# A change to a kernel

A Trainium2 kernel in raw Bass. Each change is traced through the code before it is run; then its result is given, and at the end why.

## The inputs

From the reference program:

~~~python
D_MODEL = 1024
BATCH = 1
SEQ = 512
DEPTH = 1
HEAD_DIM = 64
ROPE_THETA = 10000.0
RMS_EPS = 1e-6
NEG_INF = -1e30
Q_BLOCK = 64
A_HEADS = 8
IDX_HEADS = 8
IDX_DIM = 32
DSA_TOPK_MAX = 256
B_HEADS = 8
B_KV_HEADS = 2
B_GROUP = B_HEADS // B_KV_HEADS
CMP_LEN = 32
CMP_STRIDE = 16
CMP_HIDDEN = 128
SLC_LEN = 64
SLC_TOPN = 16
WINDOW = 512
N_GROUPS = 4
EXPERTS_PER_GROUP = 8
N_EXPERTS = N_GROUPS * EXPERTS_PER_GROUP
TOP_K_INNER = 2
D_EXPERT = 256
MOE_BLOCK = 256
IN_SPLITS = (A_HEADS * HEAD_DIM, HEAD_DIM, HEAD_DIM, IDX_HEADS * IDX_DIM, IDX_DIM, IDX_HEADS,
             B_HEADS * HEAD_DIM, 6 * B_KV_HEADS * HEAD_DIM, 3 * B_HEADS, D_MODEL, D_MODEL)
IN_WIDTH = sum(IN_SPLITS)
SPLIT_POINTS = tuple(int(v) for v in np.cumsum(IN_SPLITS)[:-1])
DEPTH_2 = 2
MIX_WIDTH = D_MODEL
ATT_WIDTH = MIX_WIDTH // 2
FOURIER_WIDTH = MIX_WIDTH - ATT_WIDTH
N_HEADS = 8
HEAD_DIM_2 = ATT_WIDTH // (2 * N_HEADS)
V_HEAD_DIM = 2 * HEAD_DIM_2
N_FGROUPS = 4
Q_BLOCK_2 = 128
def setup_inputs(seed=0):
    out = dict(first_inputs(seed))
    for name, value in second_inputs(seed + 1).items():
        if name != "x":
            out[name + "_2"] = value
    return out
def setup_inputs(seed=0):
    import zlib
    import numpy as np
    out = dict(_drawn_inputs(seed))
    spreads = {}
    factors = {'pe_k': 8.0,
     'b_group': 8.0,
     'b_expert': 8.0,
     'norm_final': 2.699,
     'ln_in_g_2': 5.126,
     'ln_in_b_2': 3.022,
     'subln_g_2': 38.45,
     'b_f_2': 34.529,
     'ln1_g_2': 3.953,
     'ln1_b_2': 3.587,
     'ln2_g_2': 3.871,
     'ln2_b_2': 10.131}
    for name, (base, spread) in spreads.items():
        noise = np.random.default_rng([zlib.crc32(name.encode()), seed]).standard_normal(out[name].shape)
        drawn = base * np.exp(spread * noise) if base else spread * noise
        out[name] = jnp.asarray(drawn.astype(out[name].dtype))
    for name, factor in factors.items():
        out[name] = (out[name] * factor).astype(out[name].dtype)
    return out
~~~

## The kernel

This version passes the check below. Parts that the changes do not touch are left out, as marked.

~~~python
from contextlib import ExitStack
import math
import numpy as np
import concourse.bass as bass
from concourse import mybir
F32 = mybir.dt.float32
F32R = mybir.dt.float32r
I32 = mybir.dt.int32
U32 = mybir.dt.uint32
ALU = mybir.AluOpType
ACT = mybir.ActivationFunctionType
AX = mybir.AxisListType.X
P = 128
S = 512
D = 1024
NT = S // P
# ... lines 17 to 19 left out
NEXP = 32
# ... lines 21 to 26 left out
ALPHA = (2.0 * 2) ** 0.25
RAW = 4
HL = 3
class Queue:
# ... lines 31 to 38 left out
    def wait(self, *toks):
        for t in toks:
            if t is None:
                continue
            if isinstance(t, list):
                self.wait(*t)
            elif self.seen.get(t[0], 0) < t[1]:
                self.seen[t[0]] = t[1]
                self.put(lambda e, t=t: e.wait_ge(t[0], t[1]))
    def do(self, fn, *toks):
        self.wait(*toks)
        self.n += 1
        self.loose = False
        sem = self.sem
        self.put(lambda e: fn(e).then_inc(sem, 1))
        return (sem, self.n)
    def go(self, fn, *toks):
        self.wait(*toks)
        self.loose = True
        self.put(fn)
    def last(self):
        assert not self.loose
        return (self.sem, self.n) if self.n else None
# ... lines 62 to 64 left out
def dma(q, slot, out, in_, *toks):
    q.wait(*toks)
    slot.n += 16
    q.eng.dma_start(out, in_).then_inc(slot.key, 16)
    return (slot.key, slot.n)
# ... lines 70 to 74 left out
        self.pos, self.top = 0, 0
# ... lines 76 to 88 left out
    def f(self, *dims):
        return self.place(F32, *dims)
    def r(self, *dims):
        return self.place(F32R, *dims)
def build_program(nc, io):
    ctx = ExitStack()
    with ctx:
        semnames = []
        def newsem(name):
            semnames.append(name)
            return ctx.enter_context(nc.semaphore("s_" + name))
        V, A, T = Queue(nc.vector, "V"), Queue(nc.scalar, "A"), Queue(nc.tensor, "T")
        G, Y = Queue(nc.gpsimd, "G"), Queue(nc.sync, "Y")
        slots = {}
        def slot(name):
            if name not in slots:
                slots[name] = Slot(newsem("d_" + name))
            return slots[name]
        M = Memory(nc)
        ti = M.place(I32, 96)
        bank = [ctx.enter_context(nc.psum_tensor(f"b{i}", [P, 512], F32)) for i in range(8)]
        pf = [None] * 8
        H2 = nc.dram_tensor("s_h2", [S, D], F32).ap()
        GT = nc.dram_tensor("s_gt", [16, P, S], F32).ap()
        TB = nc.dram_tensor("s_tb", [P * TCOLS, 4], I32).ap()
        Y2 = nc.dram_tensor("s_y2", [2 * S, D], F32).ap()
        def phase(name):
            ends = [q.last() for q in (V, A, T, G)]
            for q in (V, A, T, G):
                q.wait(*[t for t in ends if t and t[0] != q.sem], q.last())
                q.sem, q.n = newsem(f"{q.name}_{name}"), 0
            return ends
        def fr(ap):
            return ap.bitcast(F32)
        phase("init")
        ident = M.f(P)
        zeros = M.f(256)
        mneg = M.f(4)
        eps = M.f(4)
# ... lines 128 to 140 left out
        t_ident = G.do(lambda e: e.affine_select(out=ident, in_=ident, compare_op=ALU.not_equal, fill=1.0, base=0,
                                                 pattern=[[-1, P]], channel_multiplier=1), z0)
# ... lines 143 to 147 left out
        t_eps = G.do(lambda e: e.memset(eps[:, 0:1], -0.5), t_mneg)
        chunks = []
# ... lines 150 to 193 left out
        W = Stream()
# ... lines 195 to 221 left out
        def mm3(b, pairs, start, stop, *toks):
            (xh, xl), (yh, yl) = pairs
            T.wait(*toks)
            T.go(lambda e: e.matmul(b, xh, yh, start=start, stop=False, skip_group_check=True))
            T.go(lambda e: e.matmul(b, xh, yl, start=False, stop=False, skip_group_check=True))
            return T.do(lambda e: e.matmul(b, xl, yh, start=False, stop=stop, skip_group_check=True))
        def gemm_tok(xhi, xlo, kt, ks, width, nblocks, banks, evac, xready, hook=None):
            for j in range(nblocks):
                bs = banks[j % len(banks)]
                for s in range(kt // ks):
                    hi, lo, ready = W.use()
                    for kk in range(ks):
                        k = s * ks + kk
                        for t in range(NT):
                            sl = slice(t * P, t * P + P)
# ... lines 237 to 243 left out
        def gemm_feat(xhi, xlo, kt, banks, fdone, xready, hook=None):
            for s in range(kt // 4):
                hi, lo, ready = W.use()
                for kk in range(4):
                    k = s * 4 + kk
                    for f in range(2):
                        sl = slice(f * P, f * P + P)
                        tk = mm3(bank[banks[f]][:, :], ((hi[:, kk, sl], lo[:, kk, sl]), (xhi[:, k, :], xlo[:, k, :])),
                                 k == 0, k == kt - 1, ready, xready, pf[banks[f]] if k == 0 else None)
                        fdone[f] = tk
# ... lines 254 to 276 stand in the diff
        invf = M.f(32)
        posf = M.f(4)
# ... lines 279 to 282 left out
        PTC = [M.f(512) for _ in range(2)]
        BD = M.f(2, 2, 128)
        AT0 = M.pos
        TM = M.f(4, 1024)
        TM1 = M.pos
        HThi, HTlo = M.r(8, 512), M.r(8, 512)
        HT1 = M.pos
        X = M.f(4, 1024)
        XN = [PJ[:, 0, 0:1024], PJ[:, 1, 0:1024]]
# ... lines 292 to 308 stand in the diff
            dst = PJ[:, t, 448 * j:448 * j + 448]
            if t % 2:
                return V.do(lambda e: e.tensor_copy(dst, b[:, 0:448]), tk)
            return A.do(lambda e: e.activation(dst, b[:, 0:448], ACT.Copy), tk)
        QA, KA, VA, QI, KI, WI, QB, KVB, GB = 0, 512, 576, 640, 896, 928, 936, 1448, 2216
        RTr = [RT[:, i, :].rearrange("p (t d) -> p t d", t=4) for i in range(12)]
        WK = [M.f(3, 512)]
        tp = dma(A, slot("pos"), ti[:, 0:4], io["c_pos"])
# ... lines 317 to 325 left out
        for which, dst, off, add in (("sin", 2, 0.0, 0.0), ("cos", 3, 0.25, math.pi / 2)):
# ... lines 327 to 343 left out
        def rope(E, src, dst, nh, half, cs, sn, tm, *toks):
# ... lines 345 to 351 left out
            for i, (x, y) in enumerate(((x1, c), (x2, s), (x1, s), (x2, c))):
                tk = E.do(lambda e, i=i, x=x, y=y: e.tensor_tensor(tmp[i], x, y, ALU.mult), *toks)
# ... lines 354 to 361 left out
        RL = [TM[:, 2, 0:512], TM[:, 3, 0:512], TM[:, 2, 512:1024], TM[:, 3, 512:1024]]
        rlf = [t_qi] * 4
        AC = WK[0]
        def stack_steps(res, src, n, nrow, b, tmp, tmpfree, out, outfree, mcol, *toks):
            di, d, td = doubled(src, n, nrow // n, *toks)
            yield
            T.wait(pf[b], t_ident, td)
# ... lines 369 to 383 left out
        _, tk_ki = stack(PJ[:, :, KI:KI + 32], 32, 96, 0, hI[0], None, kI, None, 2, t_ki, tproj)
# ... lines 385 to 411 left out
        WA = {qt: AC[:, qt - 1, 0:(qt + 1) * P] for qt in (1, 2, 3)}
        WB = {qt: TM[:, qt - 1, 0:(qt + 1) * P] for qt in (1, 2, 3)}
# ... lines 414 to 428 left out
        GS = [M.f(512) for _ in range(4)]
        gsf = [None] * 4
        W.limit = 20 + 16
        n = 0
        for fp in range(8):
            bs = [(0, 1), (2, 3), (4, 5), (6, 7)][fp % 4]
            fd = [None, None]
            gemm_feat(HThi, HTlo, 8, bs, fd, None, hook=lambda: next(steps, None))
            for f in range(2):
                i = n % 4
                ta = A.do(lambda e, i=i, b=bs[f]: e.activation(GS[i], bank[b][:, :], ACT.Sigmoid), fd[f], gsf[i])
# ... lines 440 to 442 left out
        for _ in steps:
            pass
        phase("cmp")
        for q in (A, V, G):
            q.wait(*gsf)
        M.pos = TM1
# ... lines 449 to 452 left out
        Zt = M.f(16, 64)
        hid = M.f(2, 64)
# ... lines 455 to 457 left out
        wl = [dma(A, slot("w1k"), w1v["k"].rearrange("p a (b c) -> p (a b) c", c=P), io["w1_k"].rearrange("(j p) c -> p j c", p=P)),
              dma(A, slot("w1v"), w1v["v"].rearrange("p a (b c) -> p (a b) c", c=P), io["w1_v"].rearrange("(j p) c -> p j c", p=P)),
              dma(A, slot("w2"), w2[:, 0, :], io["w2_k"]), dma(A, slot("w2"), w2[:, 1, :], io["w2_k"]), dma(A, slot("w2"), w2[:, 2, :], io["w2_v"]),
              dma(A, slot("pe"), peT[:, 0, :], io["pe_k"]), dma(A, slot("pe"), peT[:, 1, :], io["pe_v"])]
        wl = [wl[0], wl[1], wl[4], wl[6]]
        tsg = A.do(lambda e: e.activation(GNS, PJ[:, :, GB:GB + 24], ACT.Sigmoid))
        for hi_, lo_ in VE:
            for x in (hi_, lo_):
                for c in (0, 128):
# ... lines 467 to 472 stand in the diff
                b = kvh
                di, d, td = doubled(PJ[:, :, col + 64 * kvh:col + 64 * kvh + 64], 64, 2)
                T.wait(pf[b], td)
                for t in range(NT):
                    tt = T.do(lambda e, t=t, d=d, b=b: e.transpose(bank[b][:, t * P:t * P + P], d[:, t, :], ident))
                dupf[di] = tt
                x = KV2[kvh]
                V.do(lambda e, x=x, b=b: e.tensor_copy(x[0:64, :], bank[b][0:64, :]), tt, kvf[kvh])
                tv = V.do(lambda e, x=x, b=b: e.tensor_copy(x[64:128, 0:511], bank[b][64:128, 1:512]), tt)
                pf[b] = tv
                z = Zt[:, :, 32 * kvh:32 * kvh + 31]
                pe_b = lambda k: peT[:, s_, k:k + 8].unsqueeze(2).broadcast_to([P, 8, 31])
                s0 = x[:, 0:496].rearrange("p (n j two) -> p j two n", j=8, two=2)[:, :, 0, :]
                s1 = x[:, 16:512].rearrange("p (n j two) -> p j two n", j=8, two=2)[:, :, 0, :]
                V.do(lambda e, z=z, s0=s0, pb=pe_b(0): e.tensor_tensor(z[:, 0:8, :], s0, pb, ALU.add), tv, wl, zf)
                tzv = V.do(lambda e, z=z, s1=s1, pb=pe_b(8): e.tensor_tensor(z[:, 8:16, :], s1, pb, ALU.add), tv)
                kvf[kvh] = tzv
            b = 2
# ... lines 491 to 503 stand in the diff
                    w2d = w2[:, 0:2, :].rearrange("p a b -> p (a b)")
                    tt = T.do(lambda e, kvh=kvh, w2d=w2d: e.matmul(bank[5][:, 32 * kvh:32 * kvh + 31], w2d, hid[:, 0, 32 * kvh:32 * kvh + 31], start=True, stop=True,
                                                                   skip_group_check=True), ta)
                tk0 = V.do(lambda e: e.memset(kcT, 0.0))
                for kvh in range(2):
                    for r in (0, 64):
                        tkc = V.do(lambda e, kvh=kvh: e.tensor_copy(kcT[r:r + 64, kvh, r // 2:r // 2 + 31], bank[5][r:r + 64, 32 * kvh:32 * kvh + 31]), tt, tk0)
                pf[5] = tkc
            else:
                T.wait(pf[6], ta)
                for kvh in range(2):
                    tt = T.do(lambda e, kvh=kvh: e.matmul(bank[6][0:31, 64 * kvh:64 * kvh + 64], hid[:, 1, 32 * kvh:32 * kvh + 31], w2[:, 2, :], start=True, stop=True,
                                                          skip_group_check=True))
# ... lines 517 to 532 left out
        SC = TM[:, 2, :].rearrange("p (t h n) -> p t h n", t=4, h=8)
# ... lines 534 to 537 left out
        for pr in range(4):
            b = pr % 2
            T.wait(pf[b])
# ... lines 541 to 563 left out
        for kvh in range(2):
            b = kvh
            T.wait(pf[b], v)
# ... lines 567 to 577 left out
        M.pos = AT0
        PTb = [(M.r(4, 512), M.r(4, 512))]
        assert M.pos <= TM1
        M.pos = VE1
# ... lines 582 to 588 left out
        M.pos = OAB
        OA = (M.r(4, 512), M.r(4, 512))
        OB = (M.r(4, 512), M.r(4, 512))
        M.pos = ring0
# ... lines 593 to 607 left out
        def prep_kv(i):
# ... lines 609 to 613 left out
            T.wait(pf[b], td)
# ... lines 615 to 651 left out
        def pv_part(bi, kt):
            B_ = branches[bi]
# ... lines 654 to 657 left out
            T.wait(tH[4 * bi + 3])
            started = kt > 0
            if kt == 0 and (B_["first"] or B_["cmp"]):
                T.wait(pf[ob])
# ... lines 662 to 683 left out
        for i in range(NS + 10):
            k = i - 1
            if 0 <= k < NS:
                bi, qt = todo[k]
                B_ = branches[bi]
# ... lines 689 to 730 left out
            if i < NS:
                bi, qt = todo[i]
                B_ = branches[bi]
# ... lines 734 to 743 left out
                T.wait(pf[sb_], tq, kvtok[B_["kv"]])
# ... lines 745 to 749 left out
            if 0 <= k < NS:
# ... lines 751 to 753 left out
                T.wait(pf[tb_], tP[k])
                for kt in range(qt + 1):
                    ef[k % 4] = tT[k] = T.do(lambda e, kt=kt: e.transpose(bank[tb_][:, kt * P:kt * P + P], E[:, kt * P:kt * P + P], ident))
            if pv_here:
                pv_part((i - 9) // 4, (i - 9) % 4)
        phase("merge")
        M.pos = FX
        X1 = M.f(4, 1024)
        X1E = M.pos
        MThi, MTlo = M.r(8, 512), M.r(8, 512)
# ... lines 764 to 770 stand in the diff
            g = GL[i % 2]
            s_ = slot(f"gl{i % 2}")
            dma(A, s_, g[:, 0:2, :], GT[2 * i:2 * i + 2].rearrange("f p n -> p f n"), glf[i % 2])
            glt[i] = dma(A, s_, g[:, 2:4, :], GT[8 + 2 * i:10 + 2 * i].rearrange("f p n -> p f n"))
        load_gates(0)
        load_gates(1)
        for i in range(4):
# ... lines 778 to 781 left out
            for f in range(2):
                ta = V.do(lambda e, f=f, o=o, i=i: e.tensor_tensor(MM[f][:, 0, :], bank[o + f][:, :], GL[i % 2][:, f, :], ALU.mult), fa[f], glt[i])
# ... lines 784 to 788 left out
                th = V.do(lambda e, f=f, k=k: e.tensor_copy(MThi[:, k, :], MM[f][:, 0, :]), tc)
                tl = V.do(lambda e, f=f, k=k: e.tensor_tensor(MTlo[:, k, :], MM[f][:, 0, :], fr(MThi[:, k, :]), ALU.subtract), th)
# ... lines 791 to 793 left out
        tx = [dma(A, slot("x"), X1, io["x"].rearrange("(t p) n -> p t n", p=P))]
# ... lines 795 to 798 left out
        M.pos = X1E
        HThi, HTlo = M.r(8, 512), M.r(8, 512)
        XN = [M.f(1024) for _ in range(2)]
        gB = M.f(1024)
        st = M.f(16)
        scr = M.f(1024)
        wr = M.f(8, 36)
        wrh, wrl = M.r(8, 36), M.r(8, 36)
        br = M.f(36)
        tg = dma(A, slot("g"), gB, io["norm_ffn"].partition_broadcast(P))
        twr = [dma(A, slot("wr"), wr[:, :, 0:4], io["w_group"].rearrange("(k p) n -> p k n", p=P)),
# ... lines 810 to 834 stand in the diff
        UT = M.f(128)
        ON = M.f(128)
# ... lines 837 to 885 left out
        T.wait(pf[6], pf[7], v, gu, go_)
# ... lines 887 to 946 left out
        G.wait(t_fill, v)
# ... lines 948 to 969 left out
        for j in range(NOVER):
            v = V.do(lambda e, j=j: e.scalar_tensor_tensor(out=OI[:, j, 0:8], in0=OE[:, j:j + 1].to_broadcast([P, 8]), scalar=1024.0, in1=IOF[:, 0:8], op0=ALU.mult, op1=ALU.add), v)
            v = V.do(lambda e, j=j: e.scalar_tensor_tensor(out=OI[:, j, 8:10], in0=OE[:, j:j + 1].to_broadcast([P, 2]), scalar=256.0, in1=IOF[:, 8:10], op0=ALU.mult, op1=ALU.add), v)
        OIi = M.f(8, 10).bitcast(I32)
        t_oi = V.do(lambda e: e.tensor_copy(OIi[:, 0:NOVER, :], OI[:, 0:NOVER, :]), v)
        XG = [M.f(1024) for _ in range(2)]
        XT = [(M.r(8, 128), M.r(8, 128)) for _ in range(2)]
        SG = [M.f(256) for _ in range(2)]
        AT = [(M.r(2, 128), M.r(2, 128)) for _ in range(2)]
        YS = [M.f(1024) for _ in range(2)]
# ... lines 980 to 986 stand in the diff
            s_ = slot(f"xg{i}")
            G.wait(xgf[i], t_tab, t_h2)
            s_.n += 16
            G.put(lambda e: e.indirect_dma_start(XG[i], None, H2, bass.IndirectOffsetOnAxis(TAB[:, c, 0:1].bitcast(U32), 0),
                                                 bounds_check=S - 1, oob_is_err=False).then_inc(s_.key, 16))
            gtok[c] = (s_.key, s_.n)
        tyall = []
        def tokens_in(c):
            i = c % 2
            hi, lo = XT[i]
            for g in range(2):
                b = 4 + g
                T.wait(pf[b], gtok[c])
                for k in range(4):
                    tt = T.do(lambda e, k=k, g=g, b=b: e.transpose(bank[b][:, k * P:k * P + P], XG[i][:, (4 * g + k) * P:(4 * g + k + 1) * P], ident))
                pv = bank[b][:, :].rearrange("p (k n) -> p k n", k=4)
                h, l = hi[:, 4 * g:4 * g + 4, :], lo[:, 4 * g:4 * g + 4, :]
                th = A.do(lambda e, h=h, pv=pv: e.activation(h, pv, ACT.Copy), tt, xtf[i])
                tl = V.do(lambda e, h=h, l=l, pv=pv: e.tensor_tensor(l, pv, fr(h), ALU.subtract), th)
# ... lines 1006 to 1008 left out
        def expert(c, getw, xready):
            i = c % 2
            hi, lo = XT[i]
            b = i
            for s_ in range(4):
                wh, wl_, ready, done = getw()
# ... lines 1015 to 1019 left out
            ta = A.do(lambda e: e.activation(SG[i], bank[i][:, 0:256], ACT.Silu), tk, sgf[i])
# ... lines 1021 to 1024 left out
            T.wait(pf[b], tv)
# ... lines 1026 to 1047 left out
            G.wait(ty1)
            s_.n += 16
            G.put(lambda e: e.indirect_dma_start(Y2, bass.IndirectOffsetOnAxis(TAB[:, c, 1:2].bitcast(U32), 0), YS[i], None,
                                                 bounds_check=2 * S - 1, oob_is_err=False).then_inc(s_.key, 16))
# ... lines 1052 to 1073 left out
        for q in (V, A, G):
            q.wait(*ysf)
        wg_rows = io["w_gate_up"].rearrange("e k n -> (e k) n")
        wd_rows = io["w_down"].rearrange("e k n -> (e k) n")
        OW = [M.f(2, 512) for _ in range(2)]
        OWR = [(M.r(2, 512), M.r(2, 512)) for _ in range(2)]
        owf = [[None, None], [None, None]]
        now = [0]
        def over_w(j):
            s = [0]
            def get():
# ... lines 1085 to 1087 left out
                G.wait(owf[i][0], t_oi)
# ... lines 1089 to 1102 left out
                hi, lo = OWR[i]
                th = A.do(lambda e: e.activation(hi, OW[i], ACT.Copy), (sl_.key, sl_.n), owf[i][1])
                tl = V.do(lambda e: e.tensor_tensor(lo, OW[i], fr(hi), ALU.subtract), th)
                owf[i][0] = tl
                vw = lambda x: x.rearrange("p a b -> p (a b)").rearrange("p (a b) -> p a b", a=a_)
                def done(tk):
                    owf[i][1] = tk
                return vw(hi), vw(lo), [th, tl], done
            return get
# ... lines 1112 to 1117 stand in the diff
        gather(NEXP)
        gather(NEXP + 1)
        for j in range(NOVER):
            c = NEXP + j
# ... lines 1122 to 1127 left out
        for q in engines:
            q.wait(*[t for t in ends if t], *ysf)
        for q in engines:
            kept, q.kept = q.kept, None
            with q.eng.If(many[q.name] > 0):
                for fn in kept:
                    fn(q.eng)
            q.seen = seen[q.name]
# ... lines 1136 to 1187 stand in the diff
        sel8 = M.f(4, 128)
        TOE = M.f(896)
        lamb = M.f(8)
# ... lines 1191 to 1197 stand in the diff
            for hh in range(2):
                tbo = G.do(lambda e, pr=pr, hh=hh: e.memset(bdo[64 * hh:64 * hh + 64, pr, 2 * pr + hh:2 * pr + hh + 1], 1.0 / 64), G.last())
        tse = G.do(lambda e: e.memset(sel8[0:8, :, :], 1.0), tbo)
        sv = sel8[0:8, :, :].rearrange("p r (h d) -> p r h d", h=2)
        tse = G.do(lambda e: e.affine_select(out=sv, in_=sv, compare_op=ALU.is_equal, fill=0.0, base=0,
                                             pattern=[[-2, 4], [-1, 2], [0, 64]], channel_multiplier=1), tse)
        tio = G.do(lambda e: e.iota(TOE.bitcast(I32), pattern=[[-1, 896]], base=384, channel_multiplier=1))
# ... lines 1205 to 1214 stand in the diff
            tlp = dma(A, slot("lp"), LPm, io["lam_params_2"][l].partition_broadcast(P))
            tsg_ = dma(A, slot("sg"), subg[:, 0:1], io["subln_g_2"][l])
            tbf = dma(A, slot("bf"), bfc[:, 0:4], io["b_f_2"][l])
            v = V.do(lambda e: e.tensor_tensor(LPm[:, 0:4:2, :], LPm[:, 0:4:2, :], LPm[:, 1:4:2, :], ALU.mult), tlp)
            v = V.do(lambda e: e.tensor_reduce(lamb[:, 0:2], LPm[:, 0:4:2, :], AX, ALU.add), v)
            a = A.do(lambda e: e.activation(lamb[:, 2:4], lamb[:, 0:2], ACT.Exp), v)
# ... lines 1221 to 1228 stand in the diff
            wfR = (M.r(4, 128), M.r(4, 128))
            c1 = M.f(256)
            wf = M.f(4, 128)
            tc1 = dma(A, slot("c1"), c1, io["c_c128"])
            twf = dma(A, slot("wf"), wf, io["w_f_2"][l].rearrange("g c d -> c g d"))
            v = V.do(lambda e: e.tensor_copy(C1s[0], c1), tc1)
# ... lines 1235 to 1241 stand in the diff
                return V.do(lambda e: e.tensor_tensor(lo, b, fr(hi), ALU.subtract), th)
            for fp in range(2):
                fd = [None, None]
                bs = (4, 5) if fp == 0 else (6, 7)
                gemm_feat(HThi, HTlo, 8, bs, fd, tht)
# ... lines 1247 to 1250 left out
            for g in range(4):
                for t2 in range(2):
                    b = n % 4
                    n += 1
                    for tt_ in range(2):
                        t = 2 * t2 + tt_
                        sl = slice(t * P, t * P + P)
# ... lines 1258 to 1260 left out
            for cs_ in range(2):
                for s_ in range(2):
                    hi, lo, ready = W.use()
# ... lines 1264 to 1272 left out
            for g in range(4):
                tk = mm3(bank[g][:, :], ((wfR[0][:, g, :], wfR[1][:, g, :]), (uT[0][:, g, :], uT[1][:, g, :])), True, True, tu[g], twf, pf[g])
                bias = bfc[:, g:g + 1]
# ... lines 1276 to 1300 left out
            OO = M.f(4, 512)
            sm2 = M.f(4, 16)
            SQ = [QK[:, t, 0:512] for t in range(NT)]
# ... lines 1304 to 1327 left out
            def pv_part(h, kt):
# ... lines 1329 to 1331 left out
                T.wait(tH[4 * h + 3])
                if hh == 0 and kt == 0:
                    T.wait(pf[OBK])
# ... lines 1335 to 1342 left out
            for i in range(-6, NS + 9):
# ... lines 1344 to 1394 left out
                if 0 <= k < NS:
                    T.wait(pf[TBK[k % 2]], tE[k])
                    for kt in range(4):
                        ef[k % 4] = tT[k] = T.do(lambda e: e.transpose(bank[TBK[k % 2]][:, kt * P:kt * P + P], Eb[k % 4][:, 0, kt * P:kt * P + P], ident))
                part(i + 5)
                part(i + 5)
                if (i + 3) % 4 == 0 and (i + 3) // 4 < 8:
                    h = (i + 3) // 4
# ... lines 1403 to 1414 stand in the diff
                    k = k0 + kk
                    for t in range(NT):
                        sl = slice(t * P, t * P + P)
                        b = 4 + t - 4 * j
                        tk = mm3(bank[b][:, :], ((CThi[:, k, sl], CTlo[:, k, sl]), (hi[:, kk, :], lo[:, kk, :])), first and kk == 0, last and kk == 1,
                                 ready, ready_rows.get(k), pf[b] if first and kk == 0 else None)
                        if last and kk == 1:
# ... lines 1422 to 1425 left out
            for pr in range(4):
                ta = A.do(lambda e: e.activation(SQ[pr], OO[:, pr, :], ACT.Square), too)
# ... lines 1428 to 1439 left out
            for pr in range(4):
# ... lines 1441 to 1443 left out
                a = A.do(lambda e: e.activation(CThi[:, pr, :], OO[:, pr, :], ACT.Copy), v)
                rows[pr] = V.do(lambda e: e.tensor_tensor(CTlo[:, pr, :], OO[:, pr, :], fr(CThi[:, pr, :]), ALU.subtract), a)
            wo_chunk(0, 0, False, False, rows)
            wo_chunk(0, 2, False, True, rows)
            tg1 = [dma(A, slot("lg"), gB, io["ln1_g_2"][l:l + 1, :].rearrange("a n -> (a n)").partition_broadcast(P)),
# ... lines 1449 to 1467 stand in the diff
                fa, fb = [None, None], [None, None]
                gemm_feat(HThi, HTlo, 8, (o, o + 1), fa, tht)
                s2 = []
                for f in range(2):
                    k = f
                    ta = A.do(lambda e, k=k, b=o + f: e.activation(SL[k], bank[b][:, :], ACT.Silu), fa[f], slf[k])
                    pf[o + f] = ta
                    s2.append((k, ta))
                gemm_feat(HThi, HTlo, 8, (o + 2, o + 3), fb, tht)
                for f in range(2):
                    k, ta = s2[f]
                    u = UP[f]
                    tv = V.do(lambda e, k=k, b=o + 2 + f, u=u: e.tensor_tensor(u, bank[b][:, :], SL[k], ALU.mult), fb[f], ta, upf[f])
                    pf[o + 2 + f] = tv
                    slf[k] = tv
                    th = A.do(lambda e, u=u, i=i, f=f: e.activation(FAh[:, 2 * i + f, :], u, ACT.Copy), tv)
# ... lines 1484 to 1494 stand in the diff
        "w_in_2", "lam_params_2", "subln_g_2", "w_f_2", "b_f_2", "w_o_2", "ln1_g_2", "ln1_b_2", "w_gu_2", "w_down_2", "ln2_g_2",
        "ln2_b_2", "c_cos", "c_sin", "c_c128"]
def constants():
    inv = (10000.0 ** (-np.arange(32, dtype=np.float64) / 32)).astype(np.float32)
    s = np.arange(S)
    w = 2 * np.pi * ((s[:, None] * s[None, :]) % S) / S
# ... lines 1501 to 1521 left out
def kernel(**inputs):
# ... lines 1523 to 1526 left out
    io = {n: nc.dram_tensor("in_" + n, a.shape, mybir.dt.from_np(a.dtype), kind="ExternalInput").ap() for n, a in arrays.items()}
    io["out"] = nc.dram_tensor("out_y", (S, D), F32, kind="ExternalOutput").ap()
# ... lines 1529 to 1531 left out
~~~

## The check

Each version is built for the chip and then run in the instruction-level simulator with its race detector on. The run must end, and the outputs must be finite and agree with the reference within bounds. A version can fail by a data race, a semaphore race, a deadlock, NaN or inf, wrong values, a read of memory that it has not written, or a refusal by the build. The simulator fills memory that was never written with NaN and refuses most reads of bytes that still belong to an earlier tile.

## Change 1, to the kernel above

~~~diff
--- before.py
+++ after.py
@@ -254,23 +254,61 @@
                 W.used_by(tk)
                 if hook:
                     hook()
-        def turn(src, t, hi, lo, bs, *toks):
-            for g in range(2):
-                b = bs[g]
-                T.wait(pf[b], t_ident, *toks)
-                for k in range(4):
-                    tt = T.do(lambda e, k=k, g=g, b=b: e.transpose(bank[b][:, k * P:k * P + P], src[:, (4 * g + k) * P:(4 * g + k + 1) * P], ident))
-                pv = bank[b][:, :].rearrange("p (k n) -> p k n", k=4)
-                h, l = hi[:, 4 * g:4 * g + 4, t * P:t * P + P], lo[:, 4 * g:4 * g + 4, t * P:t * P + P]
-                th = A.do(lambda e, h=h, pv=pv: e.activation(h, pv, ACT.Copy), tt)
-                tl = V.do(lambda e, h=h, l=l, pv=pv: e.tensor_tensor(l, pv, fr(h), ALU.subtract), th)
-                pf[b] = tl
-            return tt, tl
-        def rms_rows(x, st, scr, toks):
-            for t in range(NT):
-                ta = A.do(lambda e, t=t: e.activation(scr, x[:, t, :], ACT.Square, accum_out=st[:, 8 + t:9 + t]), toks, A.last())
-            tv = V.do(lambda e: e.tensor_scalar(st[:, 4:8], st[:, 8:12], 1.0 / D, 1e-6, ALU.mult, ALU.add), ta)
-            return G.do(lambda e: e.tensor_tensor(st[:, 0:4], st[:, 4:8], eps[:, 0:1].to_broadcast([P, 4]), ALU.pow), tv, t_eps)
+        def skew(n, *stages):
+            for i in range(n + len(stages) - 1):
+                for k, f in enumerate(stages):
+                    if 0 <= i - k < n:
+                        f(i - k)
+        def turning(src, hi, lo, ready, done, banks=(0, 1, 2, 3)):
+            def flip(t):
+                for g in range(2):
+                    b = banks[2 * (t % 2) + g]
+                    T.wait(pf[b], t_ident, ready[t])
+                    for k in range(4):
+                        tt = T.do(lambda e: e.transpose(bank[b][:, k * P:k * P + P], src(t)[:, (4 * g + k) * P:(4 * g + k + 1) * P], ident))
+                    done[t] = (tt, None)
+            def halve(t):
+                for g in range(2):
+                    b = banks[2 * (t % 2) + g]
+                    pv = bank[b][:, :].rearrange("p (k n) -> p k n", k=4)
+                    h, l = hi[:, 4 * g:4 * g + 4, t * P:t * P + P], lo[:, 4 * g:4 * g + 4, t * P:t * P + P]
+                    th = A.do(lambda e: e.activation(h, pv, ACT.Copy), done[t][0])
+                    pf[b] = tl = V.do(lambda e: e.tensor_tensor(l, pv, fr(h), ALU.subtract), th)
+                done[t] = (done[t][0], tl)
+            return flip, halve
+        def rms_stages(x, st, scr, ready, rs):
+            sqd = [None] * NT
+            def square(t):
+                sqd[t] = A.do(lambda e: e.activation(scr, x[:, t, :], ACT.Square, accum_out=st[:, 8 + t:9 + t]), ready[t], A.last())
+            def root(t):
+                tv = V.do(lambda e: e.tensor_scalar(st[:, 4 + t:5 + t], st[:, 8 + t:9 + t], 1.0 / D, 1e-6, ALU.mult, ALU.add), sqd[t])
+                rs[t] = G.do(lambda e: e.tensor_tensor(st[:, t:t + 1], st[:, 4 + t:5 + t], eps[:, 0:1], ALU.pow), tv, t_eps)
+            return square, root
+        def ln_stages(x, gb, bb, ln, ready, gtoks, out, half0=False):
+            bn = ln[:, 0:48].rearrange("p (t s w) -> p t s w", t=4, s=2)
+            mv = ln[:, 48:56].rearrange("p (t w) -> p t w", t=4)
+            rs, nm = ln[:, 56:60], ln[:, 60:64]
+            tk = {}
+            def stats(t):
+                v = None
+                for s_ in ((1,) if half0 else (0, 1)):
+                    v = V.do(lambda e: e.bn_stats(bn[:, t, s_, :], x[:, t, 512 * s_:512 * s_ + 512]), ready[t])
+                v = V.do(lambda e: e.bn_aggr(mv[:, t, :], bn[:, t, :, :].rearrange("p s w -> p (s w)")), v)
+                v = V.do(lambda e: e.tensor_scalar(nm[:, t:t + 1], mv[:, t, 1:2], 1e-5, None, ALU.add), v)
+                tk[t] = G.do(lambda e: e.tensor_tensor(rs[:, t:t + 1], nm[:, t:t + 1], eps[:, 0:1], ALU.pow), v, t_eps)
+            def apply(t):
+                v = V.do(lambda e: e.tensor_scalar(nm[:, t:t + 1], mv[:, t, 0:1], rs[:, t:t + 1], -1.0, ALU.mult, ALU.mult), tk[t])
+                tk[t] = A.do(lambda e: e.activation(x[:, t, :], x[:, t, :], ACT.Identity, bias=nm[:, t:t + 1], scale=rs[:, t:t + 1]), v)
+            def gain(t):
+                tk[t] = V.do(lambda e: e.tensor_tensor(x[:, t, :], x[:, t, :], gb, ALU.mult), tk[t], gtoks)
+            def offset(t):
+                g = G.do(lambda e: e.tensor_tensor(x[:, t, 0:384], x[:, t, 0:384], bb[:, 0:384], ALU.add), tk[t], gtoks)
+                v = V.do(lambda e: e.tensor_tensor(x[:, t, 384:1024], x[:, t, 384:1024], bb[:, 384:1024], ALU.add), tk[t])
+                out[t] = [g, v]
+            return stats, apply, gain, offset
+        def ln_half0(x, ln, t, tok):
+            bn = ln[:, 0:48].rearrange("p (t s w) -> p t s w", t=4, s=2)
+            return V.do(lambda e: e.bn_stats(bn[:, t, 0, :], x[:, t, 0:512]), tok)
         FX = M.pos
         PJ = M.f(4, 2240)
         RT = M.f(12, 128)
@@ -292,17 +330,17 @@
         gB = PJ[:, 2, 0:1024]
         st = M.f(16)
         scr = PJ[:, 3, 0:1024]
-        tx = dma(A, slot("x"), X, io["x"].rearrange("(t p) n -> p t n", p=P))
+        xv = io["x"].rearrange("(t p) n -> p t n", p=P)
+        tx = [dma((A, Y)[t % 2], slot(f"x{t}"), X[:, t, :], xv[:, t, :]) for t in range(NT)]
         tg = dma(A, slot("g"), gB, io["norm_mix"].partition_broadcast(P))
         W.limit = 20
         for _ in range(RAW):
             W.load()
-        tr_ = rms_rows(X, st, scr, [tx])
-        xf = [None, None]
-        for t in range(NT):
-            tn = V.do(lambda e, t=t: e.scalar_tensor_tensor(out=XN[t % 2], in0=X[:, t, :], scalar=st[:, t:t + 1], in1=gB,
-                                                            op0=ALU.mult, op1=ALU.mult), tr_, tg, xf[t % 2])
-            xf[t % 2], tht = turn(XN[t % 2], t, HThi, HTlo, (2 * (t % 2), 2 * (t % 2) + 1), tn)
+        rs_, nrm, done = [None] * NT, [None] * NT, [None] * NT
+        def scale1(t):
+            nrm[t] = V.do(lambda e: e.scalar_tensor_tensor(out=XN[t % 2], in0=X[:, t, :], scalar=st[:, t:t + 1], in1=gB,
+                                                           op0=ALU.mult, op1=ALU.mult), rs_[t], tg, done[t - 2][0] if t > 1 else None)
+        skew(NT, *rms_stages(X, st, scr, tx, rs_), scale1, *turning(lambda t: XN[t % 2], HThi, HTlo, nrm, done))
         phase("proj")
         M.pos = HT1
         def ev_proj(j, t, b, tk):
@@ -467,6 +505,7 @@
                     tz = V.do(lambda e, x=x, c=c: e.tensor_copy(x[:, :, c:c + 64], zeros.rearrange("p (a b) -> p a b", a=4)), t_zero)
         kvf = [None, None]
         zf = None
+        tz31 = V.do(lambda e: e.memset(Zt[:, :, 31:32], 0.0))
         tbd = None
         for s_, (nm, col) in enumerate((("k", KVB), ("v", KVB + 128))):
             for kvh in range(2):
@@ -491,13 +530,9 @@
             T.wait(pf[b], tzv, wl)
             for j in range(16):
                 wj = w1v[nm].rearrange("p a (b c) -> p (a b) c", c=P)[:, j, :]
-                for kvh in range(2):
-                    th = T.do(lambda e, j=j, wj=wj, kvh=kvh: e.matmul(bank[3 + kvh][:, 0:31], wj, Zt[:, j, 32 * kvh:32 * kvh + 31], start=j == 0, stop=j == 15,
-                                                                      skip_group_check=True), pf[3 + kvh] if j == 0 else None)
+                th = T.do(lambda e: e.matmul(bank[3][:, 0:63], wj, Zt[:, j, 0:63], start=j == 0, stop=j == 15), pf[3] if j == 0 else None, tz31)
             zf = th
-            for kvh in range(2):
-                ta = A.do(lambda e, s_=s_, kvh=kvh: e.activation(hid[:, s_, 32 * kvh:32 * kvh + 31], bank[3 + kvh][:, 0:31], ACT.Silu), th)
-                pf[3 + kvh] = ta
+            pf[3] = ta = A.do(lambda e: e.activation(hid[:, s_, 0:63], bank[3][:, 0:63], ACT.Silu), th)
             if nm == "k":
                 T.wait(pf[5])
                 for kvh in range(2):
@@ -764,7 +799,7 @@
         GL = [M.f(4, 512) for _ in range(2)]
         MM = [M.f(2, 512) for _ in range(2)]
         assert M.pos <= OAB
-        W.limit = 36 + 8 + 8
+        W.limit = len(chunks)
         glf = [None, None]
         glt = {}
         def load_gates(i):
@@ -810,25 +845,26 @@
                dma(A, slot("wr"), wr[:, :, 4:36], io["w_expert"].rearrange("(k p) n -> p k n", p=P))]
         tbr = [dma(A, slot("br"), br[:, 0:4], io["b_group"].partition_broadcast(P)),
                dma(A, slot("br"), br[:, 4:36], io["b_expert"].partition_broadcast(P))]
-        tr_ = rms_rows(X1, st, scr, [])
-        xf = [None, None]
-        for t in range(NT):
-            tn = V.do(lambda e, t=t: e.scalar_tensor_tensor(out=XN[t % 2], in0=X1[:, t, :], scalar=st[:, t:t + 1], in1=gB,
-                                                            op0=ALU.mult, op1=ALU.mult), tr_, tg, xf[t % 2])
-            t1, tht = turn(XN[t % 2], t, HThi, HTlo, (2 * (t % 2), 2 * (t % 2) + 1), tn)
-            t2 = dma(G, slot(f"h2{t % 2}"), H2[t * P:t * P + P, :], XN[t % 2], tn)
-            xf[t % 2] = [t1, t2]
-        t_h2 = [xf[0][1], xf[1][1]]
+        rs_, nrm, done, th2 = [None] * NT, [None] * NT, [None] * NT, [None] * NT
+        def scale2(t):
+            nrm[t] = V.do(lambda e: e.scalar_tensor_tensor(out=XN[t % 2], in0=X1[:, t, :], scalar=st[:, t:t + 1], in1=gB,
+                                                           op0=ALU.mult, op1=ALU.mult), rs_[t], tg, [done[t - 2][0], th2[t - 2]] if t > 1 else None)
+            th2[t] = dma(Y, slot(f"h2{t % 2}"), H2[t * P:t * P + P, :], XN[t % 2], nrm[t])
+        skew(NT, *rms_stages(X1, st, scr, [None] * NT, rs_), scale2, *turning(lambda t: XN[t % 2], HThi, HTlo, nrm, done))
+        t_h2 = [th2[2], th2[3]]
+        tht = [done[t][1] for t in range(NT)]
         t1 = V.do(lambda e: e.tensor_copy(wrh, wr), twr[1])
         t1 = V.do(lambda e: e.tensor_tensor(wrl, wr, fr(wrh), ALU.subtract), t1)
         LG = M.f(4, 36)
+        LT_ = M.f(512)
+        for k in range(8):
+            tk = mm3(bank[4][0:36, :], ((wrh[:, k, :], wrl[:, k, :]), (HThi[:, k, :], HTlo[:, k, :])), k == 0, k == 7, tht, t1, pf[4] if k == 0 else None)
+        pf[4] = ta = A.do(lambda e: e.activation(LT_[0:36, :], bank[4][0:36, :], ACT.Copy), tk)
+        T.wait(ta, pf[5])
         for t in range(NT):
-            b = 4 + t % 2
-            sl = slice(t * P, t * P + P)
-            for k in range(8):
-                tk = mm3(bank[b][:, 0:36], ((HThi[:, k, sl], HTlo[:, k, sl]), (wrh[:, k, :], wrl[:, k, :])), k == 0, k == 7, tht, t1, pf[b] if k == 0 else None)
-            pf[b] = V.do(lambda e, t=t, b=b: e.tensor_tensor(LG[:, t, :], bank[b][:, 0:36], br, ALU.add), tk, tbr[1])
-        tlg = pf[b]
+            tt = T.do(lambda e: e.transpose(bank[5][:, 64 * t:64 * t + 36], LT_[0:36, t * P:t * P + P], ident[0:36, 0:36]))
+        tlg = pf[5] = V.do(lambda e: e.tensor_tensor(LG, bank[5][:, 0:256].rearrange("p (t n) -> p t n", t=4)[:, :, 0:36],
+                                                     br.unsqueeze(1).broadcast_to([P, 4, 36]), ALU.add), tt, tbr[1])
         RS = M.f(16, 128)
         s4 = M.f(24, 4)
         IO32 = M.f(32)
@@ -980,7 +1016,6 @@
         xz = [G.do(lambda e, x=x: e.memset(x, 0.0)) for x in XG]
         xgf, ysf = list(xz), [None, None]
         xtf, atf, sgf = [None, None], [None, None], [None, None]
-        W.limit = W.used + 6 * NEXP
         gtok = {}
         def gather(c):
             i = c % 2
@@ -1112,6 +1147,7 @@
         engines = (V, A, T, G)
         novr = ti[0:1, 60:61]
         seen = {q.name: dict(q.seen) for q in engines}
+        rows_out = list(ysf)
         many = {q.name: q.eng.value_load(novr, min_val=0, max_val=NOVER) for q in engines}
         for q in engines:
             q.kept = []
@@ -1136,52 +1172,8 @@
             q.sem, q.n = newsem(f"{q.name}_join"), 1
             q.eng.sem_inc(q.sem, 1)
         pf[:] = [None] * 8
-        phase("final")
+        Y.wait(*phase("final"), *rows_out)
         M.pos = X1E
-        st = M.f(16)
-        YA = [M.f(1024) for _ in range(2)]
-        yf = [None, None]
-        n = 0
-        v = None
-        for k in range(2):
-            for t in range(NT):
-                i = n % 2
-                ty = dma(A, slot(f"ya{i}"), YA[i], Y2[k * S + t * P:k * S + t * P + P, :], yf[i])
-                yf[i] = V.do(lambda e, i=i, t=t: e.tensor_tensor(X1[:, t, :], X1[:, t, :], YA[i], ALU.add), ty, v if k else None)
-                n += 1
-        tsum = V.last()
-        gB = M.f(1024)
-        bB = M.f(1024)
-        scr = M.f(1024)
-        tg = dma(A, slot("g"), gB, io["norm_final"].partition_broadcast(P))
-        tr_ = rms_rows(X1, st, scr, [tsum])
-        for t in range(NT):
-            tn = V.do(lambda e, t=t: e.scalar_tensor_tensor(out=X1[:, t, :], in0=X1[:, t, :], scalar=st[:, t:t + 1], in1=gB, op0=ALU.mult, op1=ALU.mult), tr_, tg)
-        tg2 = dma(A, slot("lg"), gB, io["ln_in_g_2"].partition_broadcast(P), tn)
-        tb2 = dma(A, slot("lb"), bB, io["ln_in_b_2"].partition_broadcast(P))
-        def layernorm(x, gb, bb, ln, toks, gtoks):
-            bn = ln[:, 0:48].rearrange("p (t s w) -> p t s w", t=4, s=2)
-            mv = ln[:, 48:56].rearrange("p (t w) -> p t w", t=4)
-            rs = ln[:, 56:60]
-            outs = []
-            for t in range(NT):
-                for s_ in range(2):
-                    v = V.do(lambda e, t=t, s_=s_: e.bn_stats(bn[:, t, s_, :], x[:, t, 512 * s_:512 * s_ + 512]), toks[t])
-            for t in range(NT):
-                v2 = V.do(lambda e, t=t: e.bn_aggr(mv[:, t, :], bn[:, t, :, :].rearrange("p s w -> p (s w)")), v)
-            v = V.do(lambda e: e.tensor_scalar(ln[:, 60:64], mv[:, :, 1], 1e-5, None, ALU.add), v2)
-            g = G.do(lambda e: e.tensor_tensor(rs, ln[:, 60:64], eps[:, 0:1].to_broadcast([P, 4]), ALU.pow), v)
-            for t in range(NT):
-                v = V.do(lambda e, t=t: e.tensor_scalar(x[:, t, :], x[:, t, :], mv[:, t, 0:1], rs[:, t:t + 1], ALU.subtract, ALU.mult), g)
-                v = V.do(lambda e, t=t: e.tensor_tensor(x[:, t, :], x[:, t, :], gb, ALU.mult), v, gtoks)
-                v = V.do(lambda e, t=t: e.tensor_tensor(x[:, t, :], x[:, t, :], bb, ALU.add), v)
-                outs.append(v)
-            return outs
-        lnb = M.f(64)
-        touts = layernorm(X1, gB, bB, lnb, [tn] * 4, [tg2, tb2])
-        phase("lay")
-        M.pos = X1E
-        Hs = X1
         lnb = M.f(64)
         small = M.f(64)
         bdo = M.f(4, 8)
@@ -1191,7 +1183,31 @@
         LPm = M.f(4, 32)
         subg = M.f(4)
         bfc = M.f(8)
+        HThi, HTlo = M.r(8, 512), M.r(8, 512)
         LAY = M.pos
+        st = small[:, 0:16]
+        YA = [M.f(1024) for _ in range(8)]
+        gF, gB, bB = M.f(1024), M.f(1024), M.f(1024)
+        scr = M.f(1024)
+        tya = {}
+        for t in range(NT):
+            for k in range(2):
+                tya[t, k] = dma((A, Y)[k], slot(f"ya{t}{k}"), YA[2 * t + k], Y2[k * S + t * P:k * S + t * P + P, :])
+        tgf = dma(A, slot("g"), gF, io["norm_final"].partition_broadcast(P))
+        tgl = [dma(A, slot("lg"), gB, io["ln_in_g_2"].partition_broadcast(P)),
+               dma(A, slot("lb"), bB, io["ln_in_b_2"].partition_broadcast(P))]
+        tsum, rs_, nrm, out_, done = ([None] * NT for _ in range(5))
+        def pair(t):
+            tsum[t] = G.do(lambda e: e.tensor_tensor(YA[2 * t], YA[2 * t], YA[2 * t + 1], ALU.add), tya[t, 0], tya[t, 1])
+        def total(t):
+            tsum[t] = V.do(lambda e: e.tensor_tensor(X1[:, t, :], X1[:, t, :], YA[2 * t], ALU.add), tsum[t])
+        def scale3(t):
+            nrm[t] = V.do(lambda e: e.scalar_tensor_tensor(out=X1[:, t, :], in0=X1[:, t, :], scalar=st[:, t:t + 1], in1=gF,
+                                                           op0=ALU.mult, op1=ALU.mult), rs_[t], tgf)
+        skew(NT, pair, total, *rms_stages(X1, st, scr, tsum, rs_), scale3, *ln_stages(X1, gB, bB, lnb, nrm, tgl, out_),
+             *turning(lambda t: X1[:, t, :], HThi, HTlo, out_, done))
+        phase("lay")
+        Hs = X1
         g0 = G.do(lambda e: e.memset(bdo, 0.0))
         g0b = G.do(lambda e: e.memset(sel8, 0.0))
         for pr in range(4):
@@ -1205,10 +1221,11 @@
         v = V.do(lambda e: e.tensor_copy(TOE, TOE.bitcast(I32)), tio)
         ttoe = V.do(lambda e: e.scalar_tensor_tensor(out=TOE, in0=TOE, scalar=-1.0, in1=TOE, op0=ALU.mult, op1=ALU.max), v)
         SC32 = 32.0 ** -0.5
+        ov = io["out"].rearrange("(t p) n -> p t n", p=P)
+        tout = []
         for l in range(2):
             lam_init = 0.8 - 0.6 * math.exp(-0.3 * l)
             M.pos = LAY
-            HThi, HTlo = M.r(8, 512), M.r(8, 512)
             CT0 = M.pos
             CThi, CTlo = M.r(8, 512), M.r(8, 512)
             CT1 = M.pos
@@ -1221,8 +1238,7 @@
             v = V.do(lambda e: e.tensor_tensor(lamb[:, 4:5], lamb[:, 3:4], lamb[:, 2:3], ALU.subtract), a)
             tlam = V.do(lambda e, li=lam_init: e.tensor_scalar(lamb[:, 5:6], lamb[:, 4:5], -li, None, ALU.add), v)
             tsub = V.do(lambda e, li=lam_init: e.tensor_scalar(subg[:, 1:2], subg[:, 0:1], 1.0 - li, None, ALU.mult), tsg_)
-            for t in range(NT):
-                _, tht = turn(Hs[:, t, :], t, HThi, HTlo, (2 * (t % 2), 2 * (t % 2) + 1))
+            tht = None
             uT = (M.r(4, 512), M.r(4, 512))
             AB = (M.r(4, 4, 256), M.r(4, 4, 256))
             C1s = (M.r(256), M.r(256))
@@ -1235,7 +1251,6 @@
             tc1 = V.do(lambda e: e.tensor_tensor(C1s[1], c1, fr(C1s[0]), ALU.subtract), v)
             v = V.do(lambda e: e.tensor_copy(wfR[0], wf), twf)
             twf = V.do(lambda e: e.tensor_tensor(wfR[1], wf, fr(wfR[0]), ALU.subtract), v)
-            W.limit = W.used + 4 + 4 + 12
             tu = {}
             def halves(b, hi, lo, tk, *toks):
                 th = A.do(lambda e: e.activation(hi, b, ACT.Copy), tk, *toks)
@@ -1403,12 +1418,13 @@
                     tbias[h] = A.do(lambda e: e.activation(AB2[h % 2], TOE, ACT.Copy, scale=2.0 ** (-8.0 * (h + 1) / 8)), ttoe, abf[h % 2])
                 if 9 <= i:
                     pv_part((i - 9) // 4, (i - 9) % 4)
-            W.limit = W.used + 8
             hadd = {}
             def ev_res(j, t, b, tk):
                 d = Hs[:, t, 512 * j:512 * j + 512]
-                hadd[t] = V.do(lambda e: e.scalar_tensor_tensor(out=d, in0=d, scalar=ALPHA, in1=b[:, :], op0=ALU.mult, op1=ALU.add), tk)
-                return hadd[t]
+                hadd[t] = tk = V.do(lambda e: e.scalar_tensor_tensor(out=d, in0=d, scalar=ALPHA, in1=b[:, :], op0=ALU.mult, op1=ALU.add), tk)
+                if j == 0:
+                    ln_half0(Hs, lnb, t, tk)
+                return tk
             def wo_chunk(j, k0, first, last, ready_rows):
                 hi, lo, ready = W.use()
                 for kk in range(2):
@@ -1449,19 +1465,17 @@
                    dma(A, slot("lb"), bB, io["ln1_b_2"][l:l + 1, :].rearrange("a n -> (a n)").partition_broadcast(P))]
             for n_, k in enumerate((4, 6, 0, 2)):
                 wo_chunk(1, k, n_ == 0, n_ == 3, rows)
-            tl1 = layernorm(Hs, gB, bB, lnb, [hadd[t] for t in range(4)], tg1)
+            out_, done = [None] * NT, [None] * NT
+            skew(NT, *ln_stages(Hs, gB, bB, lnb, hadd, tg1, out_, True), *turning(lambda t: Hs[:, t, :], HThi, HTlo, out_, done, (4, 5, 6, 7)))
             phase(f"ffn{l}")
             M.pos = LAY
-            HThi, HTlo = M.r(8, 512), M.r(8, 512)
             FAh, FAl = M.r(22, 512), M.r(22, 512)
             gB, bB = M.f(1024), M.f(1024)
             SL = [M.f(512) for _ in range(2)]
             UP = [M.f(512) for _ in range(2)]
             tg1 = [dma(A, slot("lg"), gB, io["ln2_g_2"][l:l + 1, :].rearrange("a n -> (a n)").partition_broadcast(P)),
                    dma(A, slot("lb"), bB, io["ln2_b_2"][l:l + 1, :].rearrange("a n -> (a n)").partition_broadcast(P))]
-            for t in range(NT):
-                _, tht = turn(Hs[:, t, :], t, HThi, HTlo, (2 * (t % 2), 2 * (t % 2) + 1))
-            W.limit = W.used + 44 + 22
+            tht = None
             slf, upf = [None] * 2, [None] * 2
             for i in range(11):
                 o = 4 * (i % 2)
@@ -1484,11 +1498,14 @@
                     tl = G.do(lambda e, u=u, i=i, f=f: e.tensor_tensor(FAl[:, 2 * i + f, :], u, fr(FAh[:, 2 * i + f, :]), ALU.subtract), th)
                     upf[f] = tl
             gemm_tok(FAh, FAl, 22, 2, 512, 2, [(0, 1, 2, 3), (4, 5, 6, 7)], ev_res, tl)
-            tl2 = layernorm(Hs, gB, bB, lnb, [hadd[t] for t in range(4)], tg1)
+            out_, done = [None] * NT, [None] * NT
+            lns = ln_stages(Hs, gB, bB, lnb, hadd, tg1, out_, True)
+            if l == 0:
+                skew(NT, *lns, *turning(lambda t: Hs[:, t, :], HThi, HTlo, out_, done))
+            else:
+                skew(NT, *lns, lambda t: tout.append(dma(Y, slot(f"out{t}"), ov[:, t, :], Hs[:, t, :], out_[t])))
             phase(f"end{l}")
-        ov = io["out"].rearrange("(t p) n -> p t n", p=P)
-        tout = dma(Y, slot("out"), ov, Hs, tl2)
-        Y.wait(tout)
+        Y.wait(*tout)
         assert W.used == len(chunks), (W.used, len(chunks))
 _INS = ["x", "c_pos", "c_invf", "norm_mix", "w_in", "pe_k", "w1_k", "w2_k", "pe_v", "w1_v", "w2_v", "w_br_a", "w_br_b", "w_out",
         "norm_ffn", "w_group", "b_group", "w_expert", "b_expert", "w_gate_up", "w_down", "norm_final", "ln_in_g_2", "ln_in_b_2",
~~~

### Trace

1. Hunks in order.
- `turn` and `rms_rows` give way to `skew`, `turning`, `rms_stages`, `ln_stages`, `ln_half0`; banks `banks[2*(t%2)+g]`, columns of `st` and `ln`.
- X is loaded by four DMAs on A/Y, slots `x0..x3`; first skew.
- `tz31` zeroes `Zt[:, :, 31:32]`; the w1 matmul becomes `bank[3][:, 0:63]`.
- `W.limit = len(chunks)`; five later limits are removed.
- Second skew, H2 stores on Y; router via `bank[4][0:36]`, `LT_`, transposes into bank 5.
- `rows_out`, `Y.wait(*phase("final"), *rows_out)`.
- Final stage: eight `YA`, `HThi/HTlo` below `LAY`, an 11-stage skew.
- Layers: `ln_half0` in `ev_res`, skewed layernorms, four output DMAs.

2. First skew, stages square, root, scale1, flip, halve. At step i stage k runs tile i-k. `scale1(2)` is issued at i=4 and needs `done[0][0]`, set by `flip(0)` at i=3; the transposes that read `XN[0]` are covered. `flip(2)` at i=5 waits on `pf[0]`, `pf[1]`, set by `halve(0)` at i=4. `flip(3)` at i=6 uses `pf[2]`, `pf[3]` from `halve(1)` at i=5. `done[t][0]` is the last of eight transposes; the Trainium skill (PSUM — Partial Sum Buffer) states matmuls complete in program order, so both banks are done. In `halve`, V reads the bank only after `th`. Chains: `sqd` → `tv` → `rs` → `nrm`, each with its own `st` column; `scr` rewrites wait on `A.last()`. `phase("proj")` joins V, A, T, G.

3. Compress. The matmul now reads columns 0..62 of `Zt[:, j]`: 0..30 and 32..62 come from `z`, column 31 from `tz31`, which the matmul waits on. Is the memset itself ordered? It follows `phase("cmp")` and `q.wait(*gsf)` on V, and column 31 is disjoint from `z`. The "v" trip writes `z` after `zf` and bank 3 after `pf[3]`. `hid` column 31 holds Silu(0) and later reads take `32*kvh:32*kvh+31`. One group, one bank, `start=j == 0`.

4. Router. `mm3` output is 36 partitions by 512, one bank. `tht` lists four V tokens; each `tl` follows its `th`. Transposes take `LT_[0:36, ...]` with `ident[0:36, 0:36]` into `bank[5][:, 64t:64t+36]`, at columns 0, 64, 128, 192; the view `(t n)` with n=64 sliced to 36 reads only those. One PSUM input on V. `th2[2]` on slot `h20` is issued after `Y.wait(nrm[2])`, and `nrm[2]` waited on `th2[0]`, so values 16 then 32 are ordered.

5. `W.limit`. The queue that issues the weight DMAs and the meaning of `limit` lie in lines 150 to 221, left out. Whether prefetch crosses the `If` region cannot be decided from printed lines.

6. `Y.wait(*phase("final"), *rows_out)`. `phase` returns `ends` taken on the `_join` semaphores with value 1, each raised by `sem_inc` after the engine's `If`. Inside the `If` each engine waited on `ends` and `ysf`; `rows_out` covers the scatters from before the `If`. A waited on `ysf` at line 1073 and on the join tokens in `phase`. So Y2 reads on both queues follow the scatters. The new `YA` loads land at X1E plus the small tiles and 32 KiB of HT, over MoE tiles whose users V, A, T, G have joined.

7. Final skew: pair, total, square, root, scale3, stats, apply, gain, offset, flip, halve. Chain per tile: `tya` → G add → V add → A square → V → G pow → V scale3 → bn_stats → bn_aggr → nm → G pow → V nm rewrite (after `tk[t]`) → A apply → V gain → G and V offsets on disjoint columns 0:384 and 384:1024 → T waits `[g, v]`. The `tk` dict is per tile and is reassigned in stage order. `-mean*rs` as bias with scale `rs` gives (x-mean)*rs. `pf` was reset to None, and all engines joined. `st = small[:, 0:16]` is written by the accumulator before any read.

8. Slot reuse. `slot("g")`, `lg`, `lb` keep cumulative counts. In layer 0 `tg1` on `lg` goes 16→32 after `phase("lay")`, by which A has waited on V, and V consumed 16. In the layers `tg1` for ln2 follows `phase(f"ffn{l}")`; ordered the same way.

9. Layer entry without `turn`. `HThi/HTlo` now persist below `LAY` and are written by `halve`; `tht = None` relies on `phase("lay")`, `phase("ffn")`, `phase("end0")`, which make T wait on A's and V's last. The removed `turn` also carried `T.wait(pf[b])` for banks 0..3; at layer entry the `pf` entries hold `halve` tokens from the earlier phase, already passed. CT and later tiles at `LAY` overlay `YA`, `gF`, `gB`, read only before the phase. Offsets in the layer are unchanged apart from order, since HT moved from just above `LAY` to just below it.

10. HT rewrite after attention. `halve` writes HT in the ln1 skew; earlier T reads of HT precede the `wo_chunk` matmuls, whose tokens lead to `hadd` and on to `flip`. Whether lines 1276 to 1300 reuse HT bytes through `M.pos` is left out. In FFN, HT reads by `gemm_feat` precede `gemm_tok` on T, and `halve` follows `flip` on T.

11. Banks for ln1. `b = 4 + t - 4*j`: j=0 uses 4..7, j=1 uses 0..3. `flip` uses (4,5,6,7), waiting on `pf[b]`, the j=0 `ev_res` token; the assignment to `pf` lies in left-out lines, and `ready[t]` follows later V work anyway through `hadd[t]` of j=1, a higher count on the same V semaphore than every j=0 token. For ln2, j=1 uses 4..7 and `flip` uses 0..3; the same argument holds.

12. `ln_half0`. It reads `x[:, t, 0:512]` after `tk` and writes `bn[:, t, 0]`; its token is dropped. Is `bn_aggr` ordered after it? `bn_aggr` waits on `v`, the bn_stats of half 1, and that waited on `hadd[t]` of j=1. All are counts on one V semaphore within one phase: j=0 and j=1 run with no `phase` between. A wait for count n of V's semaphore requires all n increments, each attached to its instruction, so the half-0 instruction has completed. `apply` overwriting x comes later on the same chain. The earlier `bn_aggr` read of `lnb` lies before a phase. The `hadd` dict is indexed by t, as `ready[t]` needs.

13. Output. `dma(Y, slot(f"out{t}"), ..., out_[t])` waits on `[g, v]`; `Y.wait(*tout)` collects four. New semaphores number about a dozen; the total cannot be formed.

14. Space. Final stage: 32 KiB HT, 32 KiB YA, 16 KiB rows above X1E plus about 7 KiB, below the FFN stage's 88 KiB FA plus HT.

15. Weighing. No printed line shows a fault. The riskiest new access is `bn_aggr` reading the half-0 statistics, closed by `ready[t]` being `hadd[t]` of j=1. Open points are the unlimited weight prefetch, the Y reads of Y2 across the `If`, and builder acceptance of the 36-partition operands. The forecast is a pass.

Verdict before the run: it passes the check (chance of passing: 62 in 100).

### Result

The version passed the check.

## Why change 1 passed

A near version read memory that it had not written, or went out of bounds:

~~~text
RuntimeError: Attempt to read data for sbuf tensor m156_11758 (id: 162) accessed memory that's potentially conflicting with
  - m142_11492 (line 78, 
~~~

From that version to this one:

~~~diff
--- before.py
+++ after.py
@@ -1184,7 +1184,7 @@
         subg = M.f(4)
         bfc = M.f(8)
+        HThi, HTlo = M.r(8, 512), M.r(8, 512)
         LAY = M.pos
         st = small[:, 0:16]
-        HThi, HTlo = M.r(8, 512), M.r(8, 512)
         YA = [M.f(1024) for _ in range(8)]
         gF, gB, bB = M.f(1024), M.f(1024), M.f(1024)
@@ -1227,5 +1227,4 @@
             lam_init = 0.8 - 0.6 * math.exp(-0.3 * l)
             M.pos = LAY
-            HThi, HTlo = M.r(8, 512), M.r(8, 512)
             CT0 = M.pos
             CThi, CTlo = M.r(8, 512), M.r(8, 512)
@@ -1471,5 +1470,4 @@
             phase(f"ffn{l}")
             M.pos = LAY
-            HThi, HTlo = M.r(8, 512), M.r(8, 512)
             FAh, FAl = M.r(22, 512), M.r(22, 512)
             gB, bB = M.f(1024), M.f(1024)
~~~

The change removes the `turn` calls at layer entry and at FFN entry, so `gemm_feat(HThi, HTlo, 8, bs, fd, tht)` with `tht = None` reads halves that `halve` wrote in the previous phase. Both sides must therefore hold the same tile. The line that keeps this right is `HThi, HTlo = M.r(8, 512), M.r(8, 512)` placed once, above `LAY = M.pos`, with no new placement after either `M.pos = LAY`. The order comes from `phase`, which makes T wait on the last tokens of A and V.

The near version placed the pair after `LAY = M.pos` and placed it again at the top of the layer loop and after `phase(f"ffn{l}")`. Each placement starts at `LAY`, so the new pair lies on the same bytes under a new name, and no printed line writes it before the read. The message refuses a read of `m156_11758` as "potentially conflicting with" `m142_11492`; these are likely the layer's new pair and the pair that the final skew filled, since the message gives no source names.

The deciding rule is the check's, shown in the message: most reads, under a new tile, of bytes that still belong to an earlier one are refused. In the kernel before the change the repeated placement was safe because `turn` wrote the fresh pair first. On the chip the near version is not run.

The trace in hindsight. Step 9 decided it: HT persists below `LAY`, `halve` writes it and `phase` orders the read. Step 15 ranked the half-0 `bn_aggr` read as riskiest; the near run points at the HT placement. Step 9's "HT moved from just above `LAY` to just below it" holds. Step 13's "about a dozen" fits only the net growth: `x0` to `x3`, eight `ya` and four `out` make 16 new names, and with `out`, `ya0`, `ya1` dropped the net is 13. Step 1 miscounts the limits: after `W.limit = len(chunks)` the diff removes four later `W.limit` lines, not five. Step 6's "line 1073" is also off: by the printed numbering, `q.wait(*ysf)` is line 1075. Steps 5, 6, 10 and 11 rested on left-out lines. The pass settles the build's acceptance of the 36-partition operands and, for this run in the simulator only, the unlimited prefetch and the Y reads of `Y2`.

To carry over. When a change moves the producer of a buffer into an earlier phase, check that the reader uses the very tile that the producer wrote: placed once, below any position that is later reset or otherwise where no later placement is written over it before the read, and not placed again under the same name before the read.
